# A change to a kernel

A Trainium2 kernel in raw Bass. Each change is traced through the code before it is run; then its result is given, and at the end why.

## The inputs

From the reference program:

~~~python
D_MODEL = 1024
BATCH = 1
SEQ = 256
DEPTH = 2
DEC_BATCH = 8
DEC_SEQ = 4
PAST_LEN = 2048
PAGE_SIZE = 128
N_MIXERS = 2
N_A_LAYERS = (DEPTH + 1) // 2
N_B_LAYERS = DEPTH // 2
S5_GROUP = 16
S5_GROUPS = D_MODEL // S5_GROUP
S5_STATE = 64
S5_DT_MIN = 1e-3
S5_DT_MAX = 1e-1
HG_EXPAND = 128
HG_HEADS = D_MODEL // HG_EXPAND
HG_DK = HG_EXPAND
HG_FDIM = HG_HEADS * HG_DK
HG_DV = D_MODEL // HG_HEADS
HG_CHUNK = 64
PEER_HEADS = 8
PEER_NKEYS = 128
PEER_EXPERTS = PEER_NKEYS * PEER_NKEYS
PEER_TOPK = 16
PEER_DKEY = 256
PEER_HALF = PEER_DKEY // 2
PEER_BLOCK = 256
RMS_EPS = 1e-6
kernel_name = "hybrid_s5_hgrn2_peer_step"
F32 = jnp.float32
~~~

The reference program's inputs, by name, type and shape:

~~~text
x_prompt: float32 [1, 256, 1024]
x_sample: float32 [8, 4, 1024]
state_s5_re: float32 [1, 8, 64, 64]
state_s5_im: float32 [1, 8, 64, 64]
state_hgrn: float32 [1, 8, 8, 128, 128]
norm_mix: float32 [2, 1024]
norm_ffn: float32 [2, 1024]
norm_final: float32 [1024]
s5_lambda_re: float32 [1, 64, 64]
s5_lambda_im: float32 [1, 64, 64]
s5_log_dt: float32 [1, 64]
s5_b_re: float32 [1, 64, 64, 16]
s5_b_im: float32 [1, 64, 64, 16]
s5_c_re: float32 [1, 64, 16, 64]
s5_c_im: float32 [1, 64, 16, 64]
s5_d: float32 [1, 1024]
s5_w_glu: float32 [1, 1024, 2048]
hg_w_in: float32 [1, 1024, 4096]
hg_lower_bounds: float32 [2, 1024]
hg_norm_w: float32 [1, 128]
hg_w_out: float32 [1, 1024, 1024]
peer_w_q: float32 [2, 1024, 2048]
peer_keys1: float32 [2, 128, 128]
peer_keys2: float32 [2, 128, 128]
peer_u: float32 [2, 16384, 1024]
peer_v: float32 [2, 16384, 1024]
~~~

## The kernel

This version passes the check below. Parts that the changes do not touch are left out, as marked.

~~~python
from contextlib import ExitStack
import numpy as np
import concourse.bass as bass
from concourse import mybir
F32 = mybir.dt.float32
F16 = mybir.dt.float16
I32 = mybir.dt.int32
U32 = mybir.dt.uint32
ACT = mybir.ActivationFunctionType
ALU = mybir.AluOpType
AX = mybir.AxisListType
ds = bass.ds
P = 128
D = 1024
KC = D // P
TP, NB, LS = 256, 8, 4
TS = NB * LS
T = TP + TS
# ... lines 19 to 21 left out
QC = 4
HH = 8
CH = 64
NCH = TP // CH
PH, NK, TK = 8, 128, 16
# ... lines 27 to 33 left out
LOWEST = -3.0e38
# ... lines 35 to 39 left out
FIRST, _n = {}, 0
for _name, _c in SEGMENTS:
    FIRST[_name] = _n
# ... lines 43 to 49 left out
ACC = [[(c, 0, 0, T)] for c in range(6)] + \
      [[(0, T, 0, 512 - T), (1, T, 512 - T, 2 * T - 512)], [(2, T, 0, 512 - T), (3, T, 512 - T, 2 * T - 512)]]
class Count:
    def __init__(self, eng, sem):
        self.eng, self.sem, self.n, self.loop = eng, sem, 0, None
    def add(self, ins):
        ins.then_inc(self.sem, 1)
        self.n += 1
        return self.n
    def wait(self, n=None):
        v = self.n if n is None else n
        self.eng.wait_ge(self.sem, v if self.loop is None else v + self.loop)
# ... lines 62 to 69 left out
def build(nc, t_in, t_out):
    with ExitStack() as ctx:
        def sb(name, shape, dt=F32):
            return ctx.enter_context(nc.sbuf_tensor(name, shape, dt))
        def sem(name):
            return ctx.enter_context(nc.semaphore(name))
        big = sb("big", [P, NK * T])
        xT = sb("xT", [P, KC, T])
        hT = sb("hT", [P, KC, T])
# ... lines 79 to 83 left out
        ones = sb("ones", [P, P])
        iota_r = sb("iota_r", [P, NK, GT], F16)
        iota_c = sb("iota_c", [P, NC_])
        epsc = sb("epsc", [P, 1])
        normw = sb("normw", [P, 5, KC])
        std = sb("std", [P, T])
# ... lines 90 to 103 left out
        small = sb("small", [P, 256])
        ps = ctx.enter_context(nc.psum_tensor("ps", [P, 8, 512], F32))
        def bg(off, n):
            return big[:, off:off + n]
# ... lines 108 to 113 left out
        hs_hi = sem("hs_hi")
        hs_lo = sem("hs_lo")
        s_const = sem("s_const")
# ... lines 117 to 123 stand in the diff
        dv = sem("dv")
        x_ready = sem("x_ready")
        norm_sq = sem("norm_sq")
        norm_ss = sem("norm_ss")
        norm_std = sem("norm_std")
        norm_h = sem("norm_h")
# ... lines 130 to 132 left out
        def lo_done(eng, name, i, k):
            lo_half_done(eng, name, i, k, 1)
        def lo_half_done(eng, name, i, k, h):
            eng.wait_ge(lo_pool if name in BY_POOL else lo_dve, i * 2 * RING + (2 * (LO_FIRST[name] + k) + h + 1))
        def block_used(eng, name, i, k):
            eng.wait_ge(used, i * 2 * RING + 2 * (FIRST[name] + k + 1))
        def stream_segment(sp, name, before):
            src, trips = t_in[name], N_BLOCKS[name] // RING
            def load(i, k):
                sp.dma_start(ring[:, k, :], src[i * RING + k]).then_inc(loaded[k], 16)
# ... lines 143 to 151 left out
        def split_hi(act, name, i, k):
            i, k = (i, k) if k < RING else (i + 1, k - RING)
            n0 = FIRST[name]
            act.wait_ge(loaded[k], i * 16 + 16 * (n0 // RING + 1))
            scale = SC
            if name in BY_POOL:
                nc.scalar.activation(ring[:, k, :], ring[:, k, :], ACT.Copy, scale=SC).then_inc(scaled, 1)
                act.wait_ge(scaled, i * RING + (LO_FIRST[name] + k + 1))
                scale = 1.0
            for h in range(2):
                if not (n0 == 0 and isinstance(i, int) and i == 0 and k < 2):
                    act.wait_ge(used, i * 2 * RING + (2 * (n0 + k) - 3 + h))
                cols = slice(h * HALF, (h + 1) * HALF)
                nc.scalar.activation(wsp[:, k % 2, 0, cols], ring[:, k, cols], ACT.Copy,
                                     scale=scale).then_inc(hi_ready, 1)
        def split_lo(eng, name, i, k):
            i, k = (i, k) if k < RING else (i + 1, k - RING)
            for h in range(2):
                eng.wait_ge(hi_ready, i * 2 * RING + (2 * (FIRST[name] + k) + h + 1))
                cols = slice(h * HALF, (h + 1) * HALF)
                hi, lo, w = wsp[:, k % 2, 0, cols], wsp[:, k % 2, 1, cols], ring[:, k, cols]
                if name in BY_POOL:
                    nc.gpsimd.tensor_tensor(lo, w, hi, ALU.subtract).then_inc(lo_pool, 1)
                else:
                    nc.vector.scalar_tensor_tensor(out=lo, in0=w, scalar=SC, in1=hi, op0=ALU.mult,
                                                   op1=ALU.subtract).then_inc(lo_dve, 1)
        def split_pool(g, name):
# ... lines 179 to 200 stand in the diff
                body(trips - 1, False, True)
        def three_passes(out, slot, c, hi, lo, start, stop, **kw):
            w_hi, w_lo = (wsp[:, slot, f, c * P:(c + 1) * P] for f in range(2))
# ... lines 204 to 213 stand in the diff
                    if c % 4 == 3:
                        mm.then_inc(used, 1)
                if after:
                    after(i, k, first)
            per_block(pe, name, None, post, a, b)
        def high_part(c):
            return nc.scalar.activation(hs[:, 0, c, :], hT[:, c, :], ACT.Copy, scale=SC)
# ... lines 221 to 259 stand in the diff
        TAB = [bg(TMPW + 4096 * k, 4096).rearrange("p (q t) -> p q t", q=PAIRS) for k in range(4)]
        bbar = bg(34816, 1024).rearrange("p (r n) -> p r n", r=2)
        craw = bg(35840, 1024).rearrange("p (r n) -> p r n", r=2)
# ... lines 263 to 267 left out
        def s5_take(n):
            nonlocal w0
            w0 += n
            return bg(w0 - n, n)
# ... lines 272 to 458 left out
        def table_done(eng):
            eng.wait_ge(s5_tab_add, tab_add_before(8))
            eng.wait_ge(s5_tab_addv, 16)
        def fill_diag(dst, src, c, done, scale=1.0):
            for g2 in range(2):
# ... lines 464 to 466 left out
                nc.scalar.activation(d, s, ACT.Copy, scale=scale).then_inc(done, 1)
# ... lines 468 to 474 left out
        def s5_pairs_pool(g):
# ... lines 476 to 490 left out
            def body(i, first, last):
                for k in range(8):
                    add_in(i, k, first)
                    if k:
                        mul_out(i, k - 1, first)
                    elif not first:
                        mul_out(i - 1, 7, False)
            s5_trips(g, body)
            mul_out(3, 7, False)
        def s5_pairs_pe(pe):
            def transposes(i, x, first, r):
# ... lines 502 to 504 left out
                for q in range(QC):
                    mm = nc.tensor.transpose(ps[:, r, q * P:(q + 1) * P], bdiag[x][:, r, q * P:(q + 1) * P],
                                             ident[:, :])
                if r:
                    mm.then_inc(s5_tr, 1)
            def c_products(i, k, first):
# ... lines 511 to 517 left out
                for m, (r, (a, b)) in enumerate(((0, (0, 0)), (1, (0, 1)), (2, (1, 1)), (1, (1, 0)))):
                    mm = nc.tensor.matmul(ps[:, 6 + x, 0:TP], cdiag[x][:, r, q * P:(q + 1) * P],
                                          pout[k % 4][a][:, b, :], start=(q == 0 and m == 0),
                                          stop=(q == QC - 1 and m == 3))
                mm.then_inc(s5_cs, 1)
            for r in range(2):
                transposes(0, 0, True, r)
            pe.wait_ge(norm_h, KC)
            def body(i, first, last):
                for k in range(8):
                    x = k // QC
                    if k % QC == 0:
                        pe.wait_ge(s5_trc, i * 4 + 2 * x + 2)
                    if not (first and k < 2):
                        pe.wait_ge(s5_min, i * 16 + 2 * (k - 2) + 2)
                        pe.wait_ge(s5_smp, i * 8 + k - 1)
                    for r in range(2):
                        mm = nc.tensor.matmul(ps[:, 2 + 2 * (k % 2) + r, 0:T], btr[x][:, r, (k % QC) * P:(k % QC + 1) * P],
                                              hT[:, ds(i * 2 + x, 1), :].rearrange("p o t -> p (o t)"),
                                              start=True, stop=True)
                    mm.then_inc(s5_bu, 1)
                    if k >= 3:
                        c_products(i, k - 3, first)
                    elif not first:
                        c_products(i - 1, 5 + k, False)
                    if k in (1, 2):
                        transposes(i, 1, first, k - 1)
                    elif k in (5, 6) and not last:
                        transposes(i + 1, 0, False, k - 5)
# ... lines 547 to 550 left out
        def s5_pairs_act(act):
# ... lines 552 to 557 left out
            def copy_b(i, x, first):
# ... lines 559 to 561 left out
                for r in range(2):
                    nc.scalar.activation(btr[x][:, r, :], ps[:, r, :], ACT.Copy).then_inc(s5_trc, 1)
            def end_of(i, k):
                act.wait_ge(s5_scan, i * 16 + 2 * k + 2)
                nc.scalar.activation(zend[:, :, ds(i * 8 + k, 1)], zsc[k % 2][:, :, TP - 1:TP],
                                     ACT.Copy).then_inc(s5_end, 1)
# ... lines 568 to 571 left out
            def body(i, first, last):
                for k in range(8):
                    x, q = k // QC, k % QC
                    act.wait_ge(s5_bu, i * 8 + k + 1)
                    nc.scalar.activation(
                        ST[:, :, ds(i * 8 + k, 1), TP:T].rearrange("p r o t -> p r (o t)"),
                        ps[:, 2 + 2 * (k % 2):4 + 2 * (k % 2), TP:T], ACT.Copy).then_inc(s5_smp, 1)
                    if k >= 2:
                        end_of(i, k - 2)
                    elif not first:
                        end_of(i - 1, 6 + k)
                    nxt = (i, 1, first) if x == 0 else (i + 1, 0, False)
                    if q == 0 and not (x and last):
                        fill_b(*nxt)
                    elif q == 1:
                        if not first:
                            act.wait_ge(s5_cs, i * 8 + 4 * x - 4)
                        elif x == 0:
                            act.wait_ge(s5_zc, 2)
                        fill_diag(cdiag[x][:, 0:2, :], craw, i * 2 + x, s5_dc)
                        fill_diag(cdiag[x][:, 2:3, :], craw[:, 0:1, :], i * 2 + x, s5_dc, scale=-1.0)
                    elif q == 3 and not (x and last):
                        copy_b(*nxt)
# ... lines 595 to 597 left out
        def s5_pairs_dve(v, cnt):
# ... lines 599 to 627 left out
            def body(i, first, last):
                for k in range(8):
                    mul_in(i, k, first)
                    if k:
                        scan_out(i, k - 1, first)
                    elif not first:
                        scan_out(i - 1, 7, False)
                    if k % QC == 0 and not first:
                        y_prompt(i - 1, k // QC)
                    if last and k % 2:
                        s5_sample_step(v, cnt, 0, k // 2)
# ... lines 639 to 641 left out
        def s5_sample_step(v, cnt, half, s):
# ... lines 643 to 645 left out
            if s == 0:
                v.wait_ge(s5_smp, HQ * half + HQ)
                v.wait_ge(s5_s0, 16)
            else:
                v.wait_ge(s5_rec, 8 * half + 2 * s)
# ... lines 651 to 660 left out
        def s5_samples_dve(v, cnt):
            tt = nc.vector.tensor_tensor
# ... lines 663 to 668 stand in the diff
                in1=ps[:, 7, 0:TP], op0=ALU.mult, op1=ALU.add).then_inc(s5_yp, 1)
            s5_out_dve(v)
# ... lines 671 to 679 left out
        def s5_out_pe(pe):
            def body(i, first):
                for x in range(2):
                    pe.wait_ge(s5_dc, 4 * KC + i * 4 + 2 * x + 2)
                    if first:
                        pe.wait_ge(s5_min, 2 * PAIRS)
                        pe.wait_ge(s5_smp, PAIRS)
                    else:
                        pe.wait_ge(s5_yd, i * 2 + x - 1)
                    for q in range(QC):
                        for r in range(2):
                            mm = nc.tensor.matmul(ps[:, 2 + x, 0:TS], cdiag[x][:, r, q * P:(q + 1) * P],
                                                  ST[:, r, ds(i * 8 + x * QC + q, 1), TP:T].rearrange("p o t -> p (o t)"),
                                                  start=(q == 0 and r == 0), stop=(q == QC - 1 and r == 1))
                    mm.then_inc(s5_y, 1)
# ... lines 695 to 700 left out
        def s5_out_dve(v):
            with v.Fori(0, 4) as i:
                for x in range(2):
                    v.wait_ge(s5_y, i * 2 + x + 1)
                    u = hT[:, ds(i * 2 + x, 1), TP:T].rearrange("p o t -> p (o t)")
                    nc.vector.scalar_tensor_tensor(out=u, in0=u, scalar=dcol[:, ds(i * 2 + x, 1)],
                                                   in1=ps[:, 2 + x, 0:TS], op0=ALU.mult, op1=ALU.add).then_inc(s5_yd, 1)
        def s5_out_act(act):
            def gelu(c):
                act.wait_ge(s5_yp, c + 1)
                act.wait_ge(s5_yd, c + 1)
                u = hT[:, ds(c, 1), :].rearrange("p o t -> p (o t)")
                nc.scalar.activation(u, u, ACT.Gelu).then_inc(s5_g, 1)
            def body(i, first):
                for x in range(2):
                    if first:
                        act.wait_ge(s5_cs, 28 + 4 * x)
                    else:
                        act.wait_ge(s5_y, i * 2 + x - 1)
                    fill_diag(cdiag[x][:, 0:2, :], craw, i * 2 + x, s5_dc)
# ... lines 721 to 726 stand in the diff
            for c in range(KC):
                act.wait_ge(s5_g, c + 1)
                high_part(c).then_inc(hs_hi, 1)
        sig = [bg(TMPW + T * k, T) for k in range(2)]
        gated = [bg(TMPW + 2 * T + T * k, T) for k in range(2)]
        glu_sig = sem("glu_sig")
# ... lines 733 to 744 stand in the diff
                if k % 2:
                    m = k // 2
                    block_used(act, "glu", i, k)
# ... lines 748 to 754 stand in the diff
                low_part(c).then_inc(hs_lo, 1)
            def post(i, k, first):
                if k % 2:
                    m = k // 2
                    v.wait_ge(glu_sig, i * 2 + m + 1)
                    if not first:
                        v.wait_ge(glu_x, i * 2 + m - 1)
                    nc.vector.scalar_tensor_tensor(out=gated[m], in0=zbank(k - 1), scalar=UNSC, in1=sig[m],
                                                   op0=ALU.mult, op1=ALU.mult).then_inc(glu_mul, 1)
# ... lines 764 to 770 stand in the diff
        UT = (UB - UA) // RING
        o = UB * T
        def take(n, dt=None):
            nonlocal o
            a = bg(o, n)
# ... lines 776 to 796 left out
        pq = [sem(f"peer_q{L}") for L in range(2)]
# ... lines 798 to 810 left out
        pmul = [sem(f"peer_mul{L}") for L in range(2)]
        pacc = [sem(f"peer_acc{L}") for L in range(2)]
# ... lines 813 to 819 stand in the diff
                pe.wait_ge(pq[L], i * 4 + k + 1)
                if not (first and k < 2):
                    pe.wait_ge(ptk[L], i * 4 + k - 1)
                for j, (t0, w) in enumerate(TILES):
                    mm = nc.tensor.matmul(ps[0:w, k % 2, j * NK:(j + 1) * NK], qbuf[k % 2][:, t0:t0 + w],
                                          keysT[:, L, k % 2, :], start=True, stop=True)
                mm.then_inc(psc[L], 1)
            def after(i, k, first):
                if k:
# ... lines 829 to 845 stand in the diff
        def peer_topk_dve(v, cnt, L):
            vv = nc.vector
            states_out(v, L)
            for b in range(2 * PH):
# ... lines 850 to 858 left out
                for j, (_, w) in enumerate(TILES):
                    s = ps[0:w, b % 2, j * NK:(j + 1) * NK]
                    ins = vv.match_replace(rest[j][0:w, :], val[0:w, j, f, h, 0:8], s, LOWEST)
                    if j == 2:
                        ins.then_inc(ptk[L], 1)
# ... lines 864 to 911 left out
        def peer_gates_dve(v, cnt, L):
# ... lines 913 to 920 left out
            for j, (t0, w) in enumerate(TILES):
# ... lines 922 to 927 left out
                for m, (dst, sign) in enumerate(((neg_i1T, -1.0), (i2T, 1.0))):
                    vv.tensor_scalar(dst[:, t0:t0 + w], ps[:, m, 0:w], sign, None, ALU.mult).then_inc(ptc[L], 1)
# ... lines 930 to 942 left out
        def peer_u_pe(pe, L, part, a=0, b=None):
            if part == "ua":
                pe.wait_ge(pq[L], 16)
            off = 0 if part == "ua" else UA
            def free(i, k, first):
                if not (first and part == "ua"):
                    pe.wait_ge(pge[L], i * 4 + (off + k - 3))
            project(pe, f"{part}{L}", free, None, a, b)
        def peer_u_act(act, L, part, a=0, b=None):
            if part == "ua":
                states_out(act, L)
            elif a:
                act.wait_ge(ptr[L], 9)
            off = 0 if part == "ua" else UA
            def post(i, k, first):
# ... lines 958 to 964 stand in the diff
        def spread_loop(eng, body):
            for x in range(2):
                body(0, x, True)
            with eng.Fori(1, GROUPS // 2) as i:
                for x in range(2):
                    body(i, x, False)
        def of_tokens(a, i, x):
            return a[:, None, ds(i * (2 * GT) + x * GT, GT)].to_broadcast([P, NK, GT])
        def peer_g_act(act, L):
            act.wait_ge(used, 2 * FIRST[f"v{L}"])
            def body(i, x, first):
                act.wait_ge(pdf[L], i * 2 + x + 1)
                if not first:
                    act.wait_ge(pG[L], i * 2 + x - 1)
                nc.scalar.activation(hot1[x].rearrange("p j t -> p (j t)"),
                                     ps[:, 4 + 2 * x:6 + 2 * x, :].rearrange("p b n -> p (b n)"),
                                     ACT.Abs).then_inc(pab[L], 1)
                act.wait_ge(pab[L], i * 2 + x + 1)
                nc.scalar.activation(hot1[x], hot1[x], ACT.Relu, bias=1.0, scale=-1.0).then_inc(phA[L], 1)
            spread_loop(act, body)
        def peer_g_dve(v, L):
# ... lines 986 to 988 left out
            v.wait_ge(used, 2 * FIRST[f"v{L}"])
# ... lines 990 to 994 left out
            def body(i, x, first):
                if not (first and x == 0):
                    v.wait_ge(poh[L], i * 6 + 3 * x)
                vv.tensor_tensor(hot2, iota_r[:, :, :], of_tokens(i2T, i, x), ALU.is_equal).then_inc(poh[L], 1)
                if not first:
                    v.wait_ge(pG[L], i * 2 + x - 1)
                v.wait_ge(poh[L], i * 6 + 3 * x + 1)
                for f, gate in enumerate((gate_hi, gate_lo)):
                    vv.tensor_tensor(hot2g[x][f], hot2, of_tokens(gate, i, x), ALU.mult).then_inc(poh[L], 1)
                if x:
                    mul(i, 0)
                elif not first:
                    mul(i - 1, 1)
            spread_loop(v, body)
            mul(GROUPS // 2 - 1, 1)
        def peer_g_pe(pe, L):
            pe.wait_ge(ptc[L], 6)
            pe.wait_ge(pge[L], NK)
            def difference(i, x, first):
# ... lines 1014 to 1017 left out
                for b in range(2):
                    out = ps[:, 4 + 2 * x + b, :]
                    nc.tensor.matmul(out, ident_h[:, :], iota_r[:, b * nh:(b + 1) * nh, :], start=True, stop=False)
                    mm = nc.tensor.matmul(out, ident_h[:, :],
                                          of_tokens(neg_i1T, i, x)[:, 0:nh, :], start=False, stop=True)
                mm.then_inc(pdf[L], 1)
            def body(i, x, first, last=False):
                if not last:
                    difference(i, x + 1, first and x == 0)
                if not first:
                    pe.wait_ge(pmul[L], i * 2 + x - 1)
                pe.wait_ge(phA[L], i * 2 + x + 1)
                pe.wait_ge(poh[L], i * 6 + 3 * x + 3)
                for s in range(GT):
                    out = ps[:, 2 * x + s // 4, (s % 4) * NK:(s % 4 + 1) * NK]
                    for f in range(2):
                        mm = nc.tensor.matmul(out, hot1[x][:, :, s], hot2g[x][f][:, :, s], start=(f == 0), stop=(f == 1))
                mm.then_inc(pG[L], 1)
# ... lines 1036 to 1043 left out
        def peer_v_pe(pe, L):
            def post(i, k, first):
                pe.wait_ge(pal[L], i * RING + k + 1)
                hi, lo = asp[:, k % 2, 0, :], asp[:, k % 2, 1, :]
                for c in range(KC):
                    if c % 4 == 0:
                        lo_half_done(pe, f"v{L}", i, k, c // 4)
                    for bank, col, t0, w in ACC[c]:
                        mm = three_passes(ps[:, bank, col:col + w], k % 2, c, hi[:, t0:t0 + w], lo[:, t0:t0 + w],
                                          first and k == 0 and c < 6, False, skip_group_check=True)
                    if c % 4 == 3:
                        mm.then_inc(used, 1)
            per_block(pe, f"v{L}", None, post)
        def act_block(i, k):
            i, k = (i, k) if k < RING else (i + 1, k - RING)
            return act3[:, ds(i * RING + k, 1), :].rearrange("p o t -> p (o t)")
# ... lines 1060 to 1068 stand in the diff
                split_lo(v, name, i, k)
                v.wait_ge(pah[L], i * RING + k + 1)
                nc.vector.tensor_tensor(asp[:, k % 2, 1, :], act_block(i, k), asp[:, k % 2, 0, :],
                                        ALU.subtract).then_inc(pal[L], 1)
            per_block(v, f"v{L}", split, lambda i, k, first: None)
        def peer_x_dve(v, L):
            v.wait_ge(used, 2 * (FIRST[f"v{L}"] + NK))
            for c in range(KC):
                for bank, col, t0, w in ACC[c]:
                    nc.vector.scalar_tensor_tensor(out=xT[:, c, t0:t0 + w], in0=ps[:, bank, col:col + w], scalar=UNSC,
                                                   in1=xT[:, c, t0:t0 + w], op0=ALU.mult,
                                                   op1=ALU.add).then_inc(pacc[L], 1)
            v.wait_ge(pacc[L], 10)
            v.sem_inc(x_ready, 1)
# ... lines 1083 to 1085 left out
        def h3(a):
            return a.rearrange("p (h t) -> p h t", h=HH)
        Bc, K_, Q_, VT, GS, QM, QI, KM, KD, D1 = (unit(k) for k in range(10))
# ... lines 1089 to 1117 left out
        hg_ev = sem("hg_evac")
# ... lines 1119 to 1150 left out
        hg_x = sem("hg_x")
        def hg_masks_pool(g):
            g.wait_ge(x_ready, 2)
            step = [0]
            def L_(ins):
                ins.then_inc(hg_mask, 1)
# ... lines 1157 to 1189 left out
            cnt.link(vv.memset(carry[:, TP:T:LS], 0.0))
        def hg_lb_act(act):
            act.wait_ge(hg_lbm, 2)
# ... lines 1193 to 1224 stand in the diff
                    act.wait_ge(hg_m, 4)
                nc.scalar.activation(vtok[j][0:w, :], ps[0:w, 0:2, :].rearrange("p b n -> p (b n)"),
                                     ACT.Copy).then_inc(hg_tvc, 1)
# ... lines 1228 to 1230 left out
            nc.scalar.activation(qsp[:, 0], h3(QI)[:, :, TP:T], ACT.Copy, scale=SC).then_inc(hg_qh, 1)
            act.wait_ge(hg_s0, 16)
            def state_hi(h):
                if h >= 2:
                    act.wait_ge(hg_o, h - 1)
                nc.scalar.activation(ssp[h % 2][0], ss[:, h], ACT.Copy, scale=SC).then_inc(hg_sh, 1)
            state_hi(0)
            for h in range(HH):
# ... lines 1239 to 1241 left out
                for b in range(NB):
                    nc.scalar.activation(ss[:, h, b], ss[:, h, b], ACT.Copy,
                                         scale=dec[:, h, NCH + b:NCH + b + 1]).then_inc(hg_dc, 1)
                act.wait_ge(hg_o, h + 1)
                nc.scalar.activation(h3(O_)[:, h, 0:TP], ps[:, 6 + h % 2, 0:TP], ACT.Copy).then_inc(hg_oc, 1)
                nc.scalar.activation(h3(O_)[:, h, TP:T], ps[:, 6 + h % 2, TP:T], ACT.Copy,
                                     scale=UNSC).then_inc(hg_oc, 1)
                act.wait_ge(hg_oc, 2 * h + 2)
# ... lines 1250 to 1262 stand in the diff
            v.wait_ge(hg_ev, 8)
            for h in range(HH):
                cnt.add(vv.tensor_scalar(h3(Bc)[:, h, :], h3(Bc)[:, h, :], oml[:, h:h + 1], lb[:, h:h + 1],
                                         ALU.mult, ALU.add))
            cnt.wait()
            vv.tensor_scalar(Bc, Bc, F_LEAST, None, ALU.max).then_inc(hg_f, 1)
            cnt.link(tt(h3(K_), h3(K_), oml[:, :, None].to_broadcast([P, HH, T]), ALU.mult))
            v.wait_ge(hg_log, 1)
            for h in range(HH):
                vv.tensor_tensor_scan(h3(CU)[:, h, :], carry[:, :], h3(Bc)[:, h, :], 0.0, ALU.mult,
# ... lines 1273 to 1286 left out
            v.wait_ge(hg_ev, 16)
            for dst, src in ((QI, Q_), (QM, Q_), (KM, K_), (KD, K_)):
                tt(dst, dst, src, ALU.mult).then_inc(hg_m, 1)
# ... lines 1290 to 1332 left out
            def finish(h):
# ... lines 1334 to 1339 left out
                o = h3(O_)[:, h, :]
                vv.scalar_tensor_tensor(out=o, in0=o, scalar=nwv[:, 0:1], in1=h3(GS)[:, h, :], op0=ALU.mult,
                                        op1=ALU.mult).then_inc(hg_gate, 1)
            state_lo(0)
            for h in range(HH):
# ... lines 1345 to 1347 left out
                    v.wait_ge(hg_kvs, h - 1)
                sh = [TS, NB, P]
                tt(vb[h % 2][0:TS], vtok[2][0:TS, None, h * P:(h + 1) * P].to_broadcast(sh),
# ... lines 1351 to 1356 stand in the diff
            v.wait_ge(hg_gate, HH)
            for h in range(HH):
                v.wait_ge(hg_bc, h + 1)
                tt(hT[:, h, :], h3(O_)[:, h, :], ps[:, 4 + h % 4, 0:T], ALU.mult).then_inc(hg_h, 1)
                if h:
                    v.wait_ge(hs_hi, 3 * KC + h)
                    low_part(h - 1).then_inc(hs_lo, 1)
            v.wait_ge(hs_hi, 4 * KC)
            low_part(KC - 1).then_inc(hs_lo, 1)
            def post(i, k, first):
                block_used(v, "wout", i, k)
# ... lines 1368 to 1374 stand in the diff
            mm_, tr = nc.tensor.matmul, nc.tensor.transpose
            pe.wait_ge(hg_ev, 32)
            pe.wait_ge(hg_m, 4)
            for j, (t0, w) in enumerate(TILES):
                if j:
                    pe.wait_ge(hg_tvc, j)
                for h in range(HH):
                    mm = tr(ps[0:w, h // 4, (h % 4) * P:(h % 4 + 1) * P], h3(VT)[:, h, t0:t0 + w], ident[:, :])
                mm.then_inc(hg_tv, 1)
                if j:
                    pe.wait_ge(hg_tkc, j)
                for h in range(HH):
                    mm = tr(ps[0:w, 2 + h // 4, (h % 4) * P:(h % 4 + 1) * P], h3(KD)[:, h, t0:t0 + w], ident[:, :])
                mm.then_inc(hg_tk, 1)
            for j, (t0, w) in enumerate(TILES):
                if j == 2:
                    pe.wait_ge(hg_p, 2)
                for h in range(HH):
                    mm = mm_(ps[0:w, 4 + 2 * (j % 2) + h // 4, (h % 4) * w:(h % 4 + 1) * w],
                             h3(KM)[:, h, t0:t0 + w], h3(QM)[:, h, t0:t0 + w], start=True, stop=True)
                mm.then_inc(hg_s, 1)
            pe.wait_ge(hg_tvc, 3)
            pe.wait_ge(hg_tkc, 3)
            for c in range(NCH):
# ... lines 1399 to 1401 left out
                for h in range(HH):
                    mm = mm_(ps[:, 2 * (c % 2) + h // 4, (h % 4) * P:(h % 4 + 1) * P],
                             ktok[j][r0:r0 + CH, h * P:(h + 1) * P], vtok[j][r0:r0 + CH, h * P:(h + 1) * P],
                             start=True, stop=True)
                mm.then_inc(hg_kv, 1)
# ... lines 1407 to 1413 left out
            for h in range(HH):
# ... lines 1415 to 1427 left out
                for b in range(NB):
# ... lines 1429 to 1431 left out
                    for s_, q_ in ((s_hi, q_hi), (s_hi, q_lo), (s_lo, q_hi)):
                        mm = mm_(ps[:, bank, a:a + LS], s_, q_, start=False, stop=False, skip_group_check=True)
                mm.then_inc(hg_o, 1)
# ... lines 1435 to 1438 left out
                for half in range(2):
                    mm = mm_(ps[:, b0 + half, :], ktok[2][0:TS, h * P:(h + 1) * P],
                             vb[h % 2][0:TS, 4 * half:4 * half + 4, :].rearrange("p b v -> p (b v)"),
                             start=True, stop=True)
                mm.then_inc(hg_kvs, 1)
# ... lines 1444 to 1448 left out
            pe.wait_ge(hg_oc, 2 * HH)
            for h in range(HH):
                if h >= 4:
# ... lines 1452 to 1460 stand in the diff
                sp.dma_start(par[:, k, :], t_in[n]).then_inc(s5_in, 16)
            sp.dma_start(s5w, t_in["s5b"]).then_inc(s5_in, 16)
            sp.dma_start(craw, t_in["s5c"]).then_inc(s5_in, 16)
            sp.dma_start(dcol[:, :], t_in["s5d"]).then_inc(s5_in, 16)
            sp.dma_start(normw[:, :, :], t_in["normw"]).then_inc(s_par, 16)
            sp.dma_start(xT[:, :, :], t_in["xT"]).then_inc(s_x, 16)
            sp.dma_start(keysT[:, :, :, :], t_in["keysT"]).then_inc(s_keys, 16)
            sp.dma_start(lbr[:, :, :], t_in["lbr"]).then_inc(hg_in, 16)
            sp.dma_start(nwv[:, :], t_in["hgnw"]).then_inc(hg_in, 16)
            before = None
# ... lines 1471 to 1479 stand in the diff
            def L_(ins):
                ins.then_inc(s_const, 1)
                n[0] += 1
                g.wait_ge(s_const, n[0])
# ... lines 1484 to 1487 left out
            L_(nc.gpsimd.memset(ones[:, :], 1.0))
            L_(nc.gpsimd.memset(epsc[:, :], EPS))
# ... lines 1490 to 1496 left out
            g.wait_ge(s5_fin, 4)
            g.dma_start(t_out["s5f"], fin5.rearrange("p r q b -> p (r q b)")).then_inc(out_s5, 16)
            split_pool(g, "wq0")
# ... lines 1500 to 1507 stand in the diff
            g.dma_start(t_out["hgs"], ss.rearrange("p h b v -> p (h b v)")).then_inc(out_hgs, 16)
            split_pool(g, "wq1")
            split_pool(g, "ua1")
            g.wait_ge(out_s5, 16)
            g.wait_ge(out_hgp, 16)
            g.wait_ge(out_hgs, 16)
# ... lines 1514 to 1525 stand in the diff
                peer_tr_pe(pe, L)
# ... lines 1527 to 1533 stand in the diff
        @block.scalar
# ... lines 1535 to 1547 stand in the diff
                peer_u_act(act, L, "ub", 0, UT)
# ... lines 1549 to 1555 stand in the diff
        @block.vector
        def _(v):
# ... lines 1558 to 1560 left out
            v.wait_ge(s_const, 7)
# ... lines 1562 to 1580 left out
def host_layout(i):
# ... lines 1582 to 1592 left out
    glu = cols(f["s5_w_glu"][0])
    win = cols(f["hg_w_in"][0])
# ... lines 1595 to 1621 left out
OUTS = {"y": (P, KC, T), "s5f": (P, 2 * PAIRS * 9), "hgp": (P, HH * P), "hgs": (P, HH * NB * P)}
def kernel(**inputs):
# ... lines 1624 to 1629 left out
    t_out = {k: nc.dram_tensor("out_" + k, s, F32, kind="ExternalOutput").ap() for k, s in OUTS.items()}
# ... lines 1631 to 1638 left out
~~~

## The check

Each version is built for the chip and then run in the instruction-level simulator with its race detector on. The run must end, and the outputs must be finite and agree with the reference within bounds. A version can fail by a data race, a semaphore race, a deadlock, NaN or inf, wrong values, a read of memory that it has not written, or a refusal by the build. The simulator fills memory that was never written with NaN and refuses most reads of bytes that still belong to an earlier tile.

## Change 1, to the kernel above

~~~diff
--- before.py
+++ after.py
@@ -117,7 +117,7 @@
         s_x = sem("s_x")
         s_par = sem("s_par")
         s_keys = sem("s_keys")
-        out_y = sem("out_y")
+        out_y = [sem(f"out_y{k}") for k in range(2)]
         out_s5 = sem("out_s5")
         out_hgp = sem("out_hgp")
         out_hgs = sem("out_hgs")
@@ -179,22 +179,26 @@
             with g.Fori(0, N_BLOCKS[name] // RING) as i:
                 for k in range(RING):
                     split_lo(g, name, i, k)
-        def per_block(eng, name, split, post, a=0, b=None):
+        def per_block(eng, name, split, post, a=0, b=None, ahead=0, following=()):
             trips = N_BLOCKS[name] // RING
             b = trips if b is None else b
             def body(i, first, last):
                 for k in range(RING):
                     if split and not (last and k >= 2):
                         split(eng, name, i, k + 2)
+                    elif split and k - 2 < len(following):
+                        split(eng, following[k - 2], 0, k - 2)
                     post(i, k, first)
             if split and a == 0:
-                split(eng, name, 0, 0)
-                split(eng, name, 0, 1)
+                for k in range(ahead, 2):
+                    split(eng, name, 0, k)
             if a == 0:
                 body(0, True, trips == 1)
                 a = 1
             end = b - 1 if b == trips else b
-            if a < end:
+            if a + 1 == end:
+                body(a, False, False)
+            elif a < end:
                 with eng.Fori(a, end) as i:
                     body(i, False, False)
             if b == trips and a < b:
@@ -204,10 +208,12 @@
             nc.tensor.matmul(out, w_hi, hi, start=start, stop=False, **kw)
             nc.tensor.matmul(out, w_hi, lo, start=False, stop=False, **kw)
             return nc.tensor.matmul(out, w_lo, hi, start=False, stop=stop, **kw)
-        def project(pe, name, wait_bank, after=None, a=0, b=None):
+        def project(pe, name, wait_bank, after=None, a=0, b=None, inputs=None):
             def post(i, k, first):
                 wait_bank(i, k, first)
                 for c in range(KC):
+                    if inputs is not None and first and k == 0:
+                        pe.wait_ge(hs_lo, KC * inputs + c + 1)
                     if c % 4 == 0:
                         lo_half_done(pe, name, i, k, c // 4)
                     mm = three_passes(zbank(k), k % 2, c, hs[:, 0, c, :], hs[:, 1, c, :], c == 0, c == KC - 1)
@@ -221,39 +227,53 @@
         def low_part(c):
             return nc.vector.scalar_tensor_tensor(out=hs[:, 1, c, :], in0=hT[:, c, :], scalar=SC,
                                                   in1=hs[:, 0, c, :], op0=ALU.mult, op1=ALU.subtract)
-        def norm_act(act, k, sq_at):
-            if k:
-                act.wait_ge(x_ready, k)
+        def x_chunk(eng, k, c):
+            if k == 0:
+                eng.wait_ge(s_x, 16)
+            elif k == 1:
+                eng.wait_ge(glu_x, c + 1)
+            elif k == 3:
+                eng.wait_ge(hg_x, c + 1)
             else:
-                act.wait_ge(s_const, 7)
-            nc.scalar.activation(bg(sq_at, KC * T), xT[:, :, :].rearrange("p c t -> p (c t)"),
-                                 ACT.Square).then_inc(norm_sq, 1)
+                eng.wait_ge(pacc[k // 2 - 1], sum(len(ACC[m]) for m in range(c + 1)))
+        def square(c):
+            return bg(T * c, T)
+        def norm_bank(k):
+            return ps[:, 6 if k in (2, 4) else 0, 0:T]
+        def norm_act(act, k, following=None):
+            nc.scalar.activation(small[:, 176 + k:177 + k], epsc[:, 0:1], ACT.Sqrt)
+            for c in range(KC):
+                x_chunk(act, k, c)
+                nc.scalar.activation(square(c), xT[:, c, :], ACT.Square).then_inc(norm_sq, 1)
             act.wait_ge(norm_ss, k + 1)
-            nc.scalar.activation(std[:, :], ps[:, 0, 0:T], ACT.Sqrt, bias=epsc[:, 0:1],
+            nc.scalar.activation(std[:, :], norm_bank(k), ACT.Sqrt, bias=epsc[:, 0:1],
                                  scale=1.0 / D).then_inc(norm_std, 1)
+            if following:
+                split_hi(act, following, 0, 1)
             if 0 < k < 4:
                 for c in range(KC):
                     act.wait_ge(norm_h, KC * k + c + 1)
                     high_part(c).then_inc(hs_hi, 1)
-        def norm_pe(pe, k, sq_at):
-            pe.wait_ge(norm_sq, k + 1)
-            if k == 0:
-                pe.wait_ge(s_const, 7)
+        def norm_pe(pe, k):
             for c in range(KC):
-                mm = nc.tensor.matmul(ps[:, 0, 0:T], ones[:, :], bg(sq_at + c * T, T),
-                                      start=(c == 0), stop=(c == KC - 1))
+                pe.wait_ge(norm_sq, KC * k + c + 1)
+                mm = nc.tensor.matmul(norm_bank(k), ones[:, :], square(c), start=(c == 0), stop=(c == KC - 1))
             mm.then_inc(norm_ss, 1)
         def norm_dve(v, cnt, k):
             v.wait_ge(norm_std, k + 1)
             cnt.link(nc.vector.reciprocal(std[:, :], std[:, :]))
+            before = {1: 1, 2: 2, 3: 4}.get(k)
+            def low(c):
+                v.wait_ge(hs_hi, before * KC + c + 1)
+                low_part(c).then_inc(hs_lo, 1)
             for c in range(KC):
                 nc.vector.scalar_tensor_tensor(out=hT[:, c, :], in0=xT[:, c, :], scalar=normw[:, k, c:c + 1],
                                                in1=std[:, :], op0=ALU.mult, op1=ALU.mult).then_inc(norm_h, 1)
-            if 0 < k < 4:
-                before = {1: 1, 2: 2, 3: 4}[k] * KC
-                for c in range(KC):
-                    v.wait_ge(hs_hi, before + c + 1)
-                    low_part(c).then_inc(hs_lo, 1)
+                if before and c >= 2:
+                    low(c - 2)
+            if before:
+                low(KC - 2)
+                low(KC - 1)
         ST = bg(0, 2 * PAIRS * T).rearrange("p (r q t) -> p r q t", r=2, q=PAIRS)
         TMPW = 2 * PAIRS * T
         DIAG = QC * (P + 2 * GH)
@@ -663,6 +683,8 @@
             smp = ST[:, :, :, TP:T].rearrange("p r q (b s) -> p r q b s", b=NB)
             for s in range(LS):
                 s5_sample_step(v, cnt, 1, s)
+            for k in range(2):
+                split_lo(v, "glu", 0, k)
             v.wait_ge(s5_cs, PAIRS)
             nc.vector.scalar_tensor_tensor(
                 out=hT[:, KC - 1, 0:TP], in0=hT[:, KC - 1, 0:TP], scalar=dcol[:, KC - 1:KC],
@@ -721,6 +743,8 @@
                     if x or not first:
                         gelu(i * 2 + x - 1)
             body(0, True)
+            for k in range(2):
+                split_hi(act, "glu", 0, k)
             with act.Fori(1, 4) as i:
                 body(i, False)
             gelu(KC - 1)
@@ -733,12 +757,11 @@
         glu_mul = sem("glu_mul")
         glu_x = sem("glu_x")
         def glu_pe(pe):
-            pe.wait_ge(hs_lo, KC)
             pe.wait_ge(s5_min, 2 * PAIRS)
             def free(i, k, first):
                 if k % 2 == 0 and not first:
                     pe.wait_ge(glu_mul, i * 2 + k // 2 - 1)
-            project(pe, "glu", free)
+            project(pe, "glu", free, inputs=0)
         def glu_act(act):
             act.wait_ge(s5_y, KC)
             def post(i, k, first):
@@ -748,7 +771,7 @@
                     if not first:
                         act.wait_ge(glu_mul, i * 2 + m - 1)
                     nc.scalar.activation(sig[m], zbank(k), ACT.Sigmoid, scale=UNSC).then_inc(glu_sig, 1)
-            per_block(act, "glu", split_hi, post)
+            per_block(act, "glu", split_hi, post, ahead=2, following=["wq0"])
         def glu_dve(v):
             for c in range(KC):
                 v.wait_ge(hs_hi, c + 1)
@@ -764,7 +787,7 @@
                     v.wait_ge(glu_mul, i * 2 + m + 1)
                     x = xT[:, ds(i * 2 + m, 1), :].rearrange("p o t -> p (o t)")
                     nc.vector.tensor_tensor(x, x, gated[m], ALU.add).then_inc(glu_x, 1)
-            per_block(v, "glu", split_lo, post)
+            per_block(v, "glu", split_lo, post, ahead=2)
             v.wait_ge(glu_x, KC)
             v.sem_inc(x_ready, 1)
         act3 = big[:, :].rearrange("p (j t) -> p j t", j=NK)
@@ -813,7 +836,6 @@
         pah = [sem(f"peer_act_hi{L}") for L in range(2)]
         pal = [sem(f"peer_act_lo{L}") for L in range(2)]
         def peer_query_pe(pe, L):
-            pe.wait_ge(hs_lo, KC * (2, 5)[L])
             if L == 0:
                 pe.wait_ge(s_keys, 16)
             def scores(i, k, first):
@@ -829,17 +851,19 @@
                     scores(i, k - 1, first)
                 elif not first:
                     scores(i - 1, 3, False)
-            project(pe, f"wq{L}", lambda i, k, first: None if first else pe.wait_ge(pq[L], i * 4 + k - 3), after)
+            project(pe, f"wq{L}", lambda i, k, first: None if first else pe.wait_ge(pq[L], i * 4 + k - 3), after,
+                    inputs=(1, 4)[L])
             scores(3, 3, False)
         def peer_query_act(act, L):
             n0 = FIRST[f"wq{L}"]
             def post(i, k, first):
+                if first and k == 0:
+                    act.wait_ge(hs_lo, KC * (2, 5)[L])
                 block_used(act, f"wq{L}", i, k)
                 if not (first and k < 2):
                     act.wait_ge(psc[L], i * 4 + k - 1)
                 nc.scalar.activation(qbuf[k % 2], zbank(k), ACT.Copy, scale=UNSC).then_inc(pq[L], 1)
-            act.wait_ge(hs_lo, KC * (2, 5)[L])
-            per_block(act, f"wq{L}", split_hi, post)
+            per_block(act, f"wq{L}", split_hi, post, ahead=2, following=[f"ua{L}"] * 2)
         def states_out(eng, L):
             for o_ in ((out_s5,), (out_hgp, out_hgs))[L]:
                 eng.wait_ge(o_, 16)
@@ -958,7 +982,8 @@
                 block_used(act, f"{part}{L}", i, k)
                 nc.scalar.activation(act3[:, ds(i * RING + (off + k), 1), :].rearrange("p o t -> p (o t)"), zbank(k),
                                      ACT.Gelu, scale=UNSC).then_inc(pge[L], 1)
-            per_block(act, f"{part}{L}", split_hi, post, a, b)
+            per_block(act, f"{part}{L}", split_hi, post, a, b, ahead=2,
+                      following=[f"ub{L}" if part == "ua" else f"v{L}"] * 2)
         def peer_u_dve(v, L, a=0, b=None):
             per_block(v, f"ub{L}", split_lo, lambda i, k, first: None, a, b)
         GROUPS = T // GT
@@ -1060,9 +1085,13 @@
         def peer_v_act(act, L):
             act.wait_ge(pmul[L], GROUPS)
             def split(act, name, i, k):
-                split_hi(act, name, i, k)
+                if name != f"v{L}":
+                    split_hi(act, name, i, k)
+                    return
+                if not (isinstance(i, int) and i == 0 and k < 2):
+                    split_hi(act, name, i, k)
                 nc.scalar.activation(asp[:, k % 2, 0, :], act_block(i, k), ACT.Copy).then_inc(pah[L], 1)
-            per_block(act, f"v{L}", split, lambda i, k, first: None)
+            per_block(act, f"v{L}", split, lambda i, k, first: None, following=["win"] if L == 0 else [])
         def peer_v_dve(v, L):
             v.wait_ge(pmul[L], GROUPS)
             def split(v, name, i, k):
@@ -1193,32 +1222,35 @@
             for k in (1, 2):
                 nc.scalar.activation(lt[k], lt[k], ACT.Exp).then_inc(hg_lbe, 1)
         def hg_in_pe(pe):
-            pe.wait_ge(hs_lo, 3 * KC)
-            project(pe, "win", lambda i, k, first: None if first else pe.wait_ge(hg_ev, i * 4 + k - 3))
-        def hg_evac_act(act, part, fns):
-            n0 = FIRST["win"]
+            project(pe, "win", lambda i, k, first: None if first else pe.wait_ge(hg_ev, i * 4 + k - 3),
+                    inputs=2)
+        def hg_evac_act(act, trip, fns):
             def post(i, k, first):
                 block_used(act, "win", i, k)
                 for dst, fn, scale in fns:
-                    ins = nc.scalar.activation(h3(dst)[:, ds(i * 4 + (k - 8 * part), 1), :].rearrange("p o t -> p (o t)"),
+                    ins = nc.scalar.activation(h3(dst)[:, (4 * trip + k) % HH, :],
                                                zbank(k), fn, scale=scale * UNSC)
                 ins.then_inc(hg_ev, 1)
-            per_block(act, "win", split_hi, post, 2 * part, 2 * part + 2)
+            per_block(act, "win", split_hi, post, trip, trip + 1, ahead=2)
         def hg_act(act):
             act.wait_ge(x_ready, 2)
-            hg_evac_act(act, 0, [(Bc, ACT.Sigmoid, 1.0), (K_, ACT.Sigmoid, -1.0)])
+            for trip in range(2):
+                hg_evac_act(act, trip, [(Bc, ACT.Sigmoid, 1.0), (K_, ACT.Sigmoid, -1.0)])
+            hg_evac_act(act, 2, [(Q_, ACT.Silu, 1.0)])
+            hg_evac_act(act, 3, [(Q_, ACT.Silu, 1.0)])
             act.wait_ge(hg_f, 1)
             nc.scalar.activation(Bc, Bc, ACT.Ln).then_inc(hg_log, 1)
-            hg_evac_act(act, 1, [(Q_, ACT.Silu, 1.0)])
+            hg_evac_act(act, 4, [(VT, ACT.Copy, 1.0)])
             act.wait_ge(hg_cum, 8)
             nc.scalar.activation(QI, CU, ACT.Exp).then_inc(hg_e, 1)
             act.wait_ge(hg_d, 2)
             nc.scalar.activation(QM, D1, ACT.Exp).then_inc(hg_e, 1)
+            hg_evac_act(act, 5, [(VT, ACT.Copy, 1.0)])
             nc.scalar.activation(KM, D1, ACT.Exp, scale=-1.0).then_inc(hg_e, 1)
             act.wait_ge(hg_d, 4)
             nc.scalar.activation(KD, Bc, ACT.Exp).then_inc(hg_e, 1)
-            hg_evac_act(act, 2, [(VT, ACT.Copy, 1.0)])
-            hg_evac_act(act, 3, [(GS, ACT.Silu, 1.0)])
+            hg_evac_act(act, 6, [(GS, ACT.Silu, 1.0)])
+            hg_evac_act(act, 7, [(GS, ACT.Silu, 1.0)])
             for j, (_, w) in enumerate(TILES):
                 act.wait_ge(hg_tv, j + 1)
                 if j == 0:
@@ -1250,13 +1282,16 @@
                 if h >= 2:
                     act.wait_ge(hg_ssq, h - 1)
                 nc.scalar.activation(sq[h % 2], h3(O_)[:, h, :], ACT.Square).then_inc(hg_sq, 1)
+                if h == HH - 2:
+                    for k in range(2):
+                        split_hi(act, "wout", 0, k)
             act.wait_ge(hg_ssq, HH)
             nc.scalar.activation(rstd_h, ps[0:HH, 2, 0:T], ACT.Sqrt, bias=epsc[0:HH, 0:1],
                                  scale=1.0 / P).then_inc(hg_rs, 1)
             for c in range(KC):
                 act.wait_ge(hg_h, c + 1)
                 high_part(c).then_inc(hs_hi, 1)
-            per_block(act, "wout", split_hi, lambda i, k, first: None)
+            per_block(act, "wout", split_hi, lambda i, k, first: None, ahead=2, following=["wq1"])
         def hg_dve(v, cnt):
             vv = nc.vector
             tt = vv.tensor_tensor
@@ -1351,6 +1386,8 @@
                    bmask[0:TS, :, None].to_broadcast(sh), ALU.mult).then_inc(hg_vb, 1)
                 if h:
                     finish(h - 1)
+            for k in range(2):
+                split_lo(v, "wout", 0, k)
             finish(HH - 1)
             v.wait_ge(hg_rs, 1)
             vv.reciprocal(rstd_h, rstd_h).then_inc(hg_ri, 1)
@@ -1368,7 +1405,7 @@
                 x = xT[:, ds(i * 4 + k, 1), :].rearrange("p o t -> p (o t)")
                 vv.scalar_tensor_tensor(out=x, in0=zbank(k), scalar=UNSC, in1=x, op0=ALU.mult,
                                         op1=ALU.add).then_inc(hg_x, 1)
-            per_block(v, "wout", split_lo, post)
+            per_block(v, "wout", split_lo, post, ahead=2)
             v.wait_ge(hg_x, 8)
             v.sem_inc(x_ready, 1)
         def hg_pe(pe):
@@ -1452,9 +1489,7 @@
                     pe.wait_ge(hg_h, h - 3)
                 mm_(ps[:, 4 + h % 4, 0:T], spread_h[0:HH, h, :], rstd_h, start=True, stop=True).then_inc(hg_bc, 1)
             pe.wait_ge(hg_h, HH)
-            pe.wait_ge(hs_lo, 4 * KC)
-            project(pe, "wout", lambda i, k, first: None if first else pe.wait_ge(hg_x, i * 4 + k - 3))
-        SQP = 0
+            project(pe, "wout", lambda i, k, first: None if first else pe.wait_ge(hg_x, i * 4 + k - 3), inputs=3)
         @block.sync
         def _(sp):
             for k, n in enumerate(("lam_re", "lam_im", "log_dt")):
@@ -1471,9 +1506,12 @@
             for n, _ in SEGMENTS:
                 stream_segment(sp, n, before)
                 before = n
-            sp.wait_ge(norm_h, 5 * KC)
-            sp.dma_start(t_out["y"], hT[:, :, :]).then_inc(out_y, 16)
-            sp.wait_ge(out_y, 16)
+            for half in range(2):
+                c = slice(half * KC // 2, (half + 1) * KC // 2)
+                sp.wait_ge(norm_h, 4 * KC + c.stop)
+                sp.dma_start(t_out["y"][:, c, :], hT[:, c, :]).then_inc(out_y[half], 16)
+            for half in range(2):
+                sp.wait_ge(out_y[half], 16)
         @block.gpsimd
         def _(g):
             n = [0]
@@ -1500,8 +1538,8 @@
             split_pool(g, "ua0")
             g.wait_ge(x_ready, 2)
             g.dma_start(ss.rearrange("p h b v -> p (h b v)"), t_in["hgs0"]).then_inc(hg_s0, 16)
+            split_pool(g, "win")
             hg_masks_pool(g)
-            split_pool(g, "win")
             g.wait_ge(hg_S, 4)
             g.dma_start(t_out["hgp"], sall[3].rearrange("p h v -> p (h v)")).then_inc(out_hgp, 16)
             g.wait_ge(hg_Ss, 8)
@@ -1514,12 +1552,12 @@
         @block.tensor
         def _(pe):
             pe.wait_ge(s_const, 7)
-            norm_pe(pe, 0, SQP)
+            norm_pe(pe, 0)
             s5_pairs_pe(pe)
             s5_out_pe(pe)
             glu_pe(pe)
             for L in range(2):
-                norm_pe(pe, 2 * L + 1, SQP)
+                norm_pe(pe, 2 * L + 1)
                 peer_query_pe(pe, L)
                 peer_u_pe(pe, L, "ua")
                 peer_u_pe(pe, L, "ub", 0, UT)
@@ -1527,7 +1565,7 @@
                 peer_u_pe(pe, L, "ub", UT)
                 peer_g_pe(pe, L)
                 peer_v_pe(pe, L)
-                norm_pe(pe, 2 * L + 2, SQP)
+                norm_pe(pe, 2 * L + 2)
                 if L == 0:
                     hg_in_pe(pe)
                     hg_pe(pe)
@@ -1535,13 +1573,12 @@
         def _(act):
             act.wait_ge(s_const, 7)
             s5_params_act(act)
-            act.wait_ge(s_x, 16)
-            norm_act(act, 0, SQP)
+            norm_act(act, 0)
             s5_pairs_act(act)
             s5_out_act(act)
             glu_act(act)
             for L in range(2):
-                norm_act(act, 2 * L + 1, SQP)
+                norm_act(act, 2 * L + 1, f"wq{L}")
                 peer_query_act(act, L)
                 peer_u_act(act, L, "ua")
                 peer_exp_act(act, L)
@@ -1549,7 +1586,7 @@
                 peer_u_act(act, L, "ub", UT)
                 peer_g_act(act, L)
                 peer_v_act(act, L)
-                norm_act(act, 2 * L + 2, SQP)
+                norm_act(act, 2 * L + 2, "win" if L == 0 else None)
                 if L == 0:
                     hg_lb_act(act)
                     hg_act(act)
~~~

### Trace

1. Hunks in order.
 - `out_y` becomes two semaphores.
 - `per_block` gains `ahead`, `following` and an unrolled single middle trip.
 - `project` gains `inputs`, a per-chunk `hs_lo` wait.
 - `norm_act/pe/dve` go per chunk: `square(c)` in big[0:8T], bank 6 for k=2,4, a dummy Sqrt into `small[:,176+k]`, an optional `split_hi(following,0,1)`.
 - glu blocks 0 and 1 are split early, in `s5_samples_dve` and `s5_out_act`.
 - `glu_*`, `peer_query_*`, `peer_u_act`, `peer_v_act` and `hg_evac_act` take ahead/following.
 - hg_act is reordered into eight trips.
 - wout is split early. y goes out in halves. Pool runs `split_pool("win")` before the masks.

2. Who splits which block on ACT? glu: blocks 0, 1 in `s5_out_act`; `glu_act` has `ahead=2, following=["wq0"]`. In the last trip, `k >= 2` gives `k-2 < 1` only for k=2, so wq0 block 0 is split. `norm_act(1,"wq0")` splits block 1. wq0 has `following=["ua0"]*2`; ua0 gives ub0 twice; ub0 gives v0 twice; v0 gives `["win"]`, block 0; `norm_act(2,"win")` gives block 1; wout is split in `hg_act`; `following=["wq1"]` plus `norm_act(3,"wq1")`; then ua1, ub1, v1. v1 has `following=[]` and `norm_act(4,None)`. Each block is split once.

3. ua runs whole; ub is called with (0,UT) and (UT,None), the same `following`. Is "last" reached only in the second call? `if b == trips and a < b` calls `body(trips-1, False, True)`. With b=UT the tail is not taken unless UT==trips. For ua, `trips==1` would make body(0,True,True) and then a=1, b=1, so no second body. This closes.

4. The hg_evac trips: `per_block(act,"win",split_hi,post,trip,trip+1,ahead=2)`. Trip 0: body(0,True,trips==1), a=1, end=1: `a+1==end` is 2==1, false; `a<end` is false; the tail needs b==trips, false. Trip 3: a=3, b=4, end=4, a+1==end, so body(3,False,False). Trip 7: with trips=8, end=7; 8==7 is false; tail body(7,False,True). RING is 4 by `hg_ev` counts: i*4+k-3 and 8 trips for 32 blocks. The index `(4*trip+k)%HH` needs trip 0..7 over four pairs, which matches trips 0–1 Bc/K_, 2–3 Q_, 4–5 VT, 6–7 GS.

5. Is the `split_hi` target free when split early? For n0 != 0 it waits `used >= 2*(n0+k)-3+h`: for block g=n0+k, h=0 needs 2g-3, block g-2's first half. That is the same pair of wsp halves (slot k%2). glu is n0==0: at k<2 there is no wait on `used`. `wsp` is a separate buffer in an omitted line; its declaration is not printed.

6. The k<2 exemption in the first body: `split_hi(...,i,k+2)` at i=0 gives k=2: used >= 1+h, fine. In Fori the i is not an int, so it waits on i*2*RING + ..., fine.

7. ACT order against deadlock at wq0. In glu's last trip, k=2 splits wq0 block 0: it needs used >= 2*n0-3+h, the last half being 2*n0-2, i.e. glu block n0-2 (its k=2), and `loaded`. ACT then does post(k=2), nothing. At k=3 post waits glu block 3's use. PE's block k=2 needs only glu splits made earlier (blocks 2 and 3 were split in that trip's k=0,1). PE's `free` wants glu_mul from earlier. This closes. For wq0 block 1, in norm_act after the Sqrt, it needs used 2*n0-1 and 2*n0, both already reached.

8. wq is pool or DVE for lo? Pool handles `split_pool("wq0")` in `wq1`, `ua0`, `ua1`, `win` (all appear). So BY_POOL includes wq, ua, win; glu, ub, v, wout are DVE. For Pool names `split_hi` scales the ring in place, increments `scaled`, and waits `scaled >= i*RING + LO_FIRST+k+1`. ACT order of blocks is still segment order. This closes as long as order is monotone: v0 (DVE), then win, wout, wq1. The order holds.

9. Do lo splits on DVE keep order? glu blocks 0 and 1 are in `s5_samples_dve` before the `s5_cs` wait; then `per_block(ahead=2)`. The wait there is hi_ready >= 1..4, which ACT fills only in `s5_out_act`, after `body(0,True)`. Can a cycle form? ACT's body(0,True): waits `s5_cs >= 28+4x` (x=0: 28; x=1: 32), posted by PE's c_products; `s5_out_pe` runs afterwards; `fill_diag`; then `if x or not first: gelu(i*2+x-1)`: at x=1, `gelu(0)`, waiting `s5_yp >= 1` and `s5_yd >= 1`.

10. `s5_yd >= 1` comes from `s5_out_dve`, which DVE calls at the end of `s5_samples_dve`, after `s5_sample_step`, after the new `split_lo(v,"glu",0,k)`, after the `s5_cs` wait and the chunk-7 y. DVE's new `split_lo` waits `hi_ready >= 1`. ACT raises `hi_ready` first in the new `split_hi(act,"glu",0,k)`, placed after `body(0, True)`. Is any earlier `hi_ready` made? The n0==0 exemption in `split_hi` shows that glu is the first segment, so no earlier split exists in the printed lines, and glu is the only place before.

11. So does `gelu(0)` really sit inside body(0,True) before the split? The printed context in that hunk is `if x or not first:` / `gelu(i * 2 + x - 1)`, then `body(0, True)`, then the new loop. With first=True: x=0 skips, x=1 gives `gelu(0)`. `gelu` is `act.wait_ge(s5_yp, c + 1)`, `act.wait_ge(s5_yd, c + 1)`. `s5_yd` is incremented only by the printed `.then_inc(s5_yd, 1)` in `s5_out_dve`; its use elsewhere is only waits. DVE reaches `s5_out_dve(v)` after the new split_lo. The cycle would be: ACT at `s5_yd >= 1` needs DVE's `s5_out_dve`; DVE at `hi_ready >= 1` needs ACT's split_hi, which follows.

12. Could DVE pass by another route? The engines run their own streams in order, and a wait blocks the later instructions of that stream. `split_lo` has `eng.wait_ge(hi_ready, i * 2 * RING + (2 * (FIRST[name] + k) + h + 1))`: with i=0, FIRST=0, k=0, h=0 it is 1. `hi_ready` is incremented only by split_hi. FIRST["glu"] = 0: the order wq0, ua0, … follows glu, and `n0 == 0 and ... k < 2` drops the wait for the first segment. `glu` also reads hs made by the first `hs_hi` counts (`hs_hi, c + 1`), so it is first. Even were FIRST larger, no earlier split exists to meet it.
 Line 716-ish context: is the gelu hidden behind another condition? Lines 721 to 725 stand in the diff hunk, whose context starts at `if x or not first:`; line 720 is the `fill_diag` call of cdiag, so the two lines are directly in the `for x` loop.

13. Does gelu's DVE side perhaps get served earlier, by `s5_sample_step` or the pair loop? Those increment `s5_yp` through y_prompt, and `s5_rec`-like semaphores. `s5_yd`'s other producer would have to lie in an omitted line; PE's `s5_out_pe` expects `s5_yd >= i*2+x-1` for chunk counts, matching the eight increments of `s5_out_dve` (4 trips × 2). A further producer would break that count. The cycle stands.

14. Remaining places, briefly. `norm_act` writes square(c) for k=1 over big[0:8T] once `glu_x` is c+1; `sig`/`gated` lie at TMPW and above. `x_chunk` for k=2: sums of ACC lengths give 6 at c=5, 8 at c=6, 10 at c=7, agreeing with `pacc` 10. Bank 6 for k=2,4 avoids the ACC banks 0–3 of chunks 6, 7 but is not in question for chunks 0–5 only if bank 6 is free: ACC uses banks 0..5. The y halves wait 4*KC+4 and 4*KC+8, with separate semaphores.

15. Weighing: the ACT/DVE cycle of steps 10–12 is met in the S5 output stage on every schedule, before glu and the later segments. No data access found precedes it as a fault. The forecast is a hang: ACT stands at `s5_yd >= 1` in `gelu(0)`, DVE stands at `hi_ready >= 1` in `split_lo(v, "glu", 0, 0)`, and PE then starves on `s5_dc` and `hs_lo`.

Verdict before the run: it deadlocks (chance of passing: 4 in 100).

### Result

The version deadlocked.

~~~text
DeadlockException: Deadlock detected!
simulate(): machine quiescent with 15 timeline(s) still parked — deadlock:
  Core 0: DVE waits for ACT, ACT waits for DVE.
  The program has branches, so an instruction said to be still to come may never run.
  Core 0: DVE is stuck at I-10981 (TensorScalarPtr, kernel.py:176): hi_ready (Sem105) is 0 and must be >= 1. ACT I-7579 (Activation, ke
~~~

## Trying a fix

Steps 9 to 12 found this cycle. DVE's stop at kernel.py:176, hi_ready (Sem105) 0 against 1, is the early `split_lo(v, "glu", 0, 0)`; the message is cut at ACT's I-7579. Moving DVE's split behind `s5_out_dve(v)` supplies `s5_yd` first and keeps ACT's early split.

~~~diff
--- before.py
+++ after.py
@@ -684,6 +684,4 @@
             for s in range(LS):
                 s5_sample_step(v, cnt, 1, s)
-            for k in range(2):
-                split_lo(v, "glu", 0, k)
             v.wait_ge(s5_cs, PAIRS)
             nc.vector.scalar_tensor_tensor(
@@ -691,4 +689,6 @@
                 in1=ps[:, 7, 0:TP], op0=ALU.mult, op1=ALU.add).then_inc(s5_yp, 1)
             s5_out_dve(v)
+            for k in range(2):
+                split_lo(v, "glu", 0, k)
             v.wait_ge(s5_end, PAIRS)
             er, ei = (ST[:, r, :, TP - 1:TP].rearrange("p q o -> p (q o)") for r in range(2))
~~~

DVE now raises all eight `s5_yd` before it waits for `hi_ready`, so `gelu(0)` passes and ACT's two splits supply counts 1 to 4. The `lo_dve` order is unchanged, since `ahead=2` still skips both blocks. The wout pair has no such cycle in the printed lines: ACT splits before its last head. The remaining risk is a hidden fault, such as an alias of `wsp` or `small`, or a mask wait behind Pool's moved win split. Chance of passing: 77 in 100.

The patched version passed the check.

The pass confirms that putting DVE's two glu splits behind `s5_out_dve(v)` cures the cycle; it was not run on a chip. ACT keeps its early half. DVE gives up splitting before its `s5_cs` wait. By the code, ACT's half could instead go ahead of its first `s5_yd` wait. The forecast's alias and mask risks rested on left-out lines. No run tested the other hunks alone.

## Why change 1 failed

Two in-order streams deadlock when each waits for an increment that the other issues only later. The rule comes from the code's waits and from the Trainium skill's "The Big Picture" page: each engine has its own instruction stream, and engines synchronize only through semaphores. Before the change both halves of the glu split came after the S5 output stage, in `glu_act` and `glu_dve`. A chip would hang too (not run).

The trace in hindsight. The verdict was right, and steps 9 to 12 decided it. Step 15 is false in "PE then starves on `s5_dc` and `hs_lo`": PE stops at `s5_dc`, i = 1, x = 0, with target 4*8 + 4 + 0 + 2 = 38 against the 36 that ACT has given, and the `hs_lo` wait is never reached. Step 5 took `wsp` as a separate buffer without seeing its declaration, and step 13 read `y_prompt` through left-out lines. The pass of the patched version shows that the added splits as a whole satisfy the simulator and its race detector; it proves nothing about the chip.

To carry over. When paired work on two engines is moved earlier and one half waits for the other, list the waits that stand before the half that is waited for. Check that none needs, directly or through a third engine, an increment that the waiting engine issues only after its own new half.
